# A change to a kernel

A Trainium2 kernel in Tile. Each change is traced through the code before it is run; then its result is given, and at the end why.

## The inputs

From the reference program:

~~~python
D_MODEL = 2048
BATCH = 1
SEQ = 256
DEPTH = 2
N_A_LAYERS = DEPTH // 2
N_B_LAYERS = DEPTH - N_A_LAYERS
RWKV_HEAD_DIM = 64
RWKV_HEADS = D_MODEL // RWKV_HEAD_DIM
DECAY_LORA = max(32, int(round(1.8 * D_MODEL ** 0.5 / 32)) * 32)
AAA_LORA = max(32, int(round(1.8 * D_MODEL ** 0.5 / 32)) * 32)
GATE_LORA = max(32, int(round(0.6 * D_MODEL ** 0.8 / 32)) * 32)
N_MIX = 6
GN_EPS = 64e-5
L2_EPS = 1e-12
HEAD_DIM = 64
N_Q_HEADS = D_MODEL // HEAD_DIM
N_KV_HEADS = max(1, N_Q_HEADS // 8)
Q_PER_KV = N_Q_HEADS // N_KV_HEADS
WINDOW = 128
BLOCK = 128
ROPE_THETA = 10000.0
D_FF = 4 * D_MODEL
RMS_EPS = 1e-6
kernel_name = "yoco_rwkv7_swa_sink_hybrid"
_drawn_inputs = setup_inputs
def setup_inputs(seed: int = 0) -> dict:
    key = jax.random.key(seed)
    ks = list(jax.random.split(key, 40))
    f32 = jnp.float32
    nxt = lambda: ks.pop()
    nrm = lambda shape, scale: jax.random.normal(nxt(), shape, f32) * scale
    D, nA, nB = D_MODEL, N_A_LAYERS, N_B_LAYERS
    H, N = RWKV_HEADS, RWKV_HEAD_DIM
    return {
        "x": nrm((BATCH, SEQ, D), 1.0),
        "a_norm": 1.0 + nrm((nA, D), 0.02),
        "a_mix": jax.random.uniform(nxt(), (nA, N_MIX, D), f32),
        "a_w_rkv": nrm((nA, 3, D, D), D ** -0.5),
        "a_w0": jax.random.uniform(nxt(), (nA, D), f32, -6.0, 0.0),
        "a_w1": nrm((nA, D, DECAY_LORA), D ** -0.5),
        "a_w2": nrm((nA, DECAY_LORA, D), 0.1 * DECAY_LORA ** -0.5),
        "a_a0": nrm((nA, D), 0.5),
        "a_a1": nrm((nA, D, AAA_LORA), D ** -0.5),
        "a_a2": nrm((nA, AAA_LORA, D), 0.1 * AAA_LORA ** -0.5),
        "a_g1": nrm((nA, D, GATE_LORA), D ** -0.5),
        "a_g2": nrm((nA, GATE_LORA, D), GATE_LORA ** -0.5),
        "a_k_k": 0.85 + nrm((nA, D), 0.05),
        "a_k_a": 1.0 + nrm((nA, D), 0.05),
        "a_r_k": nrm((nA, H, N), 0.1),
        "a_ln_x_w": 1.0 + nrm((nA, D), 0.02),
        "a_ln_x_b": nrm((nA, D), 0.02),
        "a_w_out": nrm((nA, D, D), D ** -0.5),
        "mlp_norm": 1.0 + nrm((DEPTH, D), 0.02),
        "mlp_w_up": nrm((DEPTH, D, D_FF), D ** -0.5),
        "mlp_w_down": nrm((DEPTH, D_FF, D), D_FF ** -0.5),
        "kv_norm": 1.0 + nrm((D,), 0.02),
        "w_kv": nrm((D, 2 * N_KV_HEADS * HEAD_DIM), D ** -0.5),
        "k_norm": 1.0 + nrm((HEAD_DIM,), 0.02),
        "b_norm": 1.0 + nrm((nB, D), 0.02),
        "b_w_q": nrm((nB, D, N_Q_HEADS * HEAD_DIM), D ** -0.5),
        "b_q_norm": 1.0 + nrm((nB, HEAD_DIM), 0.02),
        "b_sinks": nrm((nB, N_Q_HEADS), 0.5),
        "b_w_o": nrm((nB, N_Q_HEADS * HEAD_DIM, D), (N_Q_HEADS * HEAD_DIM) ** -0.5),
    }
def setup_inputs(seed=0):
    import zlib
    import numpy as np
    out = dict(_drawn_inputs(seed))
    spreads = {}
    factors = {'a_norm': 2.826,
     'a_w1': 8.0,
     'a_w2': 8.0,
     'a_k_k': 2.78,
     'a_ln_x_w': 5.281,
     'a_ln_x_b': 5.145,
     'kv_norm': 8.0,
     'k_norm': 8.0,
     'b_norm': 8.0,
     'b_q_norm': 8.0,
     'b_sinks': 64.0}
    for name, (base, spread) in spreads.items():
        noise = np.random.default_rng([zlib.crc32(name.encode()), seed]).standard_normal(out[name].shape)
        drawn = base * np.exp(spread * noise) if base else spread * noise
        out[name] = __import__('jax').numpy.asarray(drawn.astype(out[name].dtype))
    for name, factor in factors.items():
        out[name] = (out[name] * factor).astype(out[name].dtype)
    return out
~~~

## The kernel

This version passes the check below. Parts that the changes do not touch are left out, as marked.

~~~python
import math
from collections import deque
from itertools import chain
from contextlib import ExitStack
import numpy as np
import concourse.bass as bass
import concourse.tile as tile
from concourse import mybir
F32 = mybir.dt.float32
F32R = mybir.dt.float32r
AF = mybir.ActivationFunctionType
ALU = mybir.AluOpType
AX = mybir.AxisListType
P = 128
T = 256
D = 2048
KT = D // P
NPAIR = 16
NCH = 4
FF = 8192
RMS_EPS = 1e-6
GN_EPS = 64e-5
EM = math.exp(-0.5)
NXA, NXB = 32, 16
F0 = 0.6
F1 = (3.5, 1.5, 2.5, 2.0, 2.0)
FM = 1.2
FS = 1.3
SIDE = 1.2
PH, PR = 6, (5, 8)
PB = dict(acc=2, ps=2, mg=2, y=1, gn=1)
WB = dict(rv=3, bt=2, st=2, sv=2, ta=2, sq=2, ei=2, nr=2, mk=2)
VECS = ["a_norm", "mix0", "mix1", "mix2", "mix3", "mix4", "mix5", "w0", "a0", "k_k", "k_a", "r_k",
        "ln_w", "ln_b", "mlp_norm0", "kv_norm", "b_norm", "mlp_norm1"]
VI = {n: i for i, n in enumerate(VECS)}
def _consts():
    c = {}
    p = np.arange(P)
    c["ident"] = np.eye(P)
    c["hsel"] = p[:, None] // 64 == np.arange(2)[None, :]
    c["bones"] = (p[:, None] // 64 == p[None, :] // 64).astype(np.float32)
    s = p[:, None] % 64
    t = np.arange(64)[None, :]
    c["msc"] = np.concatenate([s <= t, s < t], axis=1)
    c["strict"] = s < t
    c["i64"] = s == t
    for b in (16, 32):
        c[f"off{b}"] = (s // (2 * b) == t // (2 * b)) & (s // b < t // b)
    sm = np.ones((P, NCH, 65))
    sm[:, :, 0] = 0
    c["scan"] = sm.reshape(P, -1)
    return _pack(c)
def _consts2():
    c = {}
    i = np.arange(P)[:, None]
    j = np.arange(P)[None, :]
    neg = -1e30
    own = np.where(j <= i, 0.0, neg)
    prev = np.where(j > i, 0.0, neg)
    c["amask"] = np.concatenate([own, prev, own], axis=1)
    half = 32
    inv = np.power(np.float32(10000.0), -np.arange(half, dtype=np.float32) / np.float32(half)).astype(np.float32)
    ang = np.arange(T, dtype=np.float32)[:, None] * inv[None, :]
    for nm, f in (("cos", np.cos), ("sin", np.sin)):
        v = f(ang.astype(np.float64)).astype(np.float32).reshape(2, P, half).transpose(1, 0, 2)
        c[nm] = v.reshape(P, 64)
    return _pack(c)
def _pack(c):
    at, parts, off = {}, [], 0
    for k, v in c.items():
        v = np.asarray(v, np.float32)
        at[k] = (off, v.shape[1])
        off += v.shape[1]
        parts.append(v)
    return np.ascontiguousarray(np.concatenate(parts, axis=1)), at
CST, CAT = _consts()
CST2, CAT2 = _consts2()
S1W = 7 * T + 4
def s1_views(x):
    def c3(a, w=64):
        return x[:, a:a + NCH * w].rearrange("p (c t) -> p c t", c=NCH)
    bk = x[:, 2 * T:4 * T].rearrange("p (c a t) -> p c a t", c=NCH, a=2)
    return c3(0), c3(T), bk, x[:, 4 * T:5 * T], c3(5 * T, 65), c3(6 * T + 4)
class K:
    def __init__(self, tc, d, out, stop=None, dbg=None):
        self.tc, self.nc, self.d, self.out, self.stop, self.dbg = tc, tc.nc, d, out, stop, dbg or {}
    def c(self, name):
        o, w = CAT[name]
        return self.cst[:, o:o + w]
    def c2(self, name):
        o, w = CAT2[name]
        return self.cst2[:, o:o + w]
    def vec(self, name, kt):
        i = VI[name] * KT + kt
        return self.par[:, i:i + 1]
    def xlt(self, name, dt=F32R, tag="xa"):
        shape = [P, 2, T] if dt == F32R else [P, 512]
        return self.xl.tile(shape, dt, tag=tag, bufs=NXA if tag == "xa" else NXB, name=name)
    def t2(self, tag, name):
        return self.wk.tile([P, 512], F32, tag=tag, bufs=WB[tag], name=name)
    def ps(self, name, tag="ps"):
        return self.pp.tile([P, 512], F32, tag=tag, bufs=PB[tag], name=name)
    def acc(self, name):
        self.nacc += 1
        return self.ps(name, self.acc_tags[self.nacc % len(self.acc_tags)])
    def split(self, raw, q, name):
        nc = self.nc
        src = raw[q // 2][:, (q % 2) * 512:(q % 2 + 1) * 512]
        wh = self.wsp.tile([P, 512], F32R, tag="wh", name=f"wh_{name}")
        wl = self.wsp.tile([P, 512], F32R, tag="wl", name=f"wl_{name}")
        nc.scalar.activation(wh, src, AF.Copy)
        nc.vector.tensor_tensor(wl, src, wh.bitcast(F32), ALU.subtract)
        return wh, wl
    def load(self, src, name):
        raws = []
        for a in range(0, src.shape[1], 1024):
            b = min(a + 1024, src.shape[1])
            raw = self.wraw.tile([P, 1024], F32, tag="raw", name=f"raw_{name}_{a}")
            self.nc.sync.dma_start(raw[:, :b - a], src[:, a:b])
            raws.append(raw)
        return raws
    def gemm_c(self, src, xt, name):
        nc = self.nc
        raw = self.load(src.rearrange("p k c -> p (k c)"), name)
        ps = self.acc(f"ps_{name}")
        for q in range(4):
            wh, wl = self.split(raw, q, f"{name}_{q}")
# ... lines 128 to 134 left out
    def gemm_t(self, srcs, xt, name, evac):
        nc = self.nc
        pss = [self.acc(f"ps_{name}_{t}") for t in range(2)]
        nk = 4 * len(srcs)
        for g, src in enumerate(srcs):
            raw = self.load(src.rearrange("p k c -> p (k c)"), f"{name}_{g}")
            for q in range(4):
                kb = 4 * g + q
                wh, wl = self.split(raw, q, f"{name}_{g}_{q}")
                for t in range(2):
                    tt = slice(t * P, (t + 1) * P)
                    nc.tensor.matmul(pss[t], xt[kb][:, 0, tt], wh, start=(kb == 0), stop=False)
                    nc.tensor.matmul(pss[t], xt[kb][:, 1, tt], wh, start=False, stop=False)
                    nc.tensor.matmul(pss[t], xt[kb][:, 0, tt], wl, start=False, stop=(kb == nk - 1))
        for t in range(2):
            evac(t, pss[t])
    def rsqrt(self, v, n, name):
        y = self.sm.tile([P, n], F32, tag=f"ry{n}", bufs=2, name=f"y_{name}")
        self.nc.gpsimd.tensor_tensor(y, v, self.mhalf[:, :n], ALU.pow)
        return y
    def rstd(self, h, name, vector=False):
        nc = self.nc
        ss = self.sm.tile([P, 2, 4], F32, tag="ss", name=f"ss_{name}")
        for t in range(2):
            for n in range(4):
                on_v = vector and n % 2 == 0
                junk = self.sm.tile([P, 512], mybir.dt.bfloat16, tag="junkv" if on_v else "junk", name=f"junk_{name}{t}{n}")
# ... lines 162 to 166 left out
        v = self.sm.tile([P, 2], F32, tag="ssv", name=f"v_{name}")
# ... lines 168 to 170 left out
    def rstd_row(self, rs, name):
        nc = self.nc
        ps = self.ps(f"rb_{name}")
        for t in range(2):
            dg = self.sm.tile([P, P], F32, tag="dg", name=f"dg_{name}{t}")
            nc.vector.tensor_scalar(dg, self.c("ident"), rs[:, t:t + 1], None, ALU.mult)
            nc.tensor.matmul(ps[:, t * P:(t + 1) * P], self.ones, dg, start=True, stop=True)
        rb = self.sm.tile([P, T], F32, tag="rb", name=f"rbs_{name}")
        nc.scalar.activation(rb, ps[:, :T], AF.Copy)
        return rb
    def xT(self, h, gains, name, tags, banks=("ps",)):
        nc = self.nc
        res = [[] for _ in gains]
        for g in range(KT // 2):
            ps = self.ps(f"xT_{name}{g}", banks[g % len(banks)])
            for jj in range(2):
                kt = 2 * g + jj
# ... lines 188 to 190 left out
            for jj in range(2):
                kt = 2 * g + jj
                src = ps[:, jj * T:(jj + 1) * T]
                for i, gn in enumerate(gains):
                    x = self.xlt(f"x_{name}{i}_{kt}", F32R, tags[i][kt // 8])
                    nc.scalar.activation(x[:, 0, :], src, AF.Copy, scale=self.vec(gn, kt))
                    nc.vector.scalar_tensor_tensor(x[:, 1, :], src, self.vec(gn, kt), x[:, 0, :].bitcast(F32),
                                                   ALU.mult, ALU.subtract)
                    res[i].append(x)
        return res
    def run(self):
        tc, nc, d = self.tc, self.nc, self.d
        with ExitStack() as es:
            self.cp = es.enter_context(tc.tile_pool(name="cp", bufs=1))
            self.xl = es.enter_context(tc.tile_pool(name="xl", bufs=1))
            self.wraw = es.enter_context(tc.tile_pool(name="wraw", bufs=4))
            self.wsp = es.enter_context(tc.tile_pool(name="wsp", bufs=3))
            self.cst = self.cp.tile([P, CST.shape[1]], F32, name="cst")
            self.par = self.cp.tile([P, len(VECS) * KT], F32, name="par")
            self.rowv = self.cp.tile([P, 160], F32, name="rowv")
            self.ones = self.cp.tile([P, P], F32, name="ones")
# ... lines 212 to 216 left out
            self.mhalf = self.cp.tile([P, 8], F32, name="mhalf")
            h = None
            nc.vector.memset(self.mhalf, -0.5)
            self.pp = es.enter_context(tc.tile_pool(name="pp", bufs=1, space=bass.MemoryType.PSUM))
            self.nacc = 0
            for stop, accs, part in (("rwkv", ("acc",), self.rwkv_in_order),
                                     ("mlp0", ("acc", "mg"), lambda h: self.mlp(h, 0, "xa", "xb")),
                                     ("attn", ("acc",), self.attention),
                                     (None, ("acc", "mg"), lambda h: self.mlp(h, 1, "xb", "xa"))):
                self.acc_tags = accs
                with tc.tile_pool(name=f"sm{stop}", bufs=1) as self.sm:
                    h = part(h)
# ... lines 229 to 231 left out
    def store(self, h):
        for t in range(2):
            for n in range(4):
                self.nc.sync.dma_start(self.out[t * P:(t + 1) * P, n * 512:(n + 1) * 512], h[t][n])
    def load_h(self, name, eng):
        h = [[None] * 4 for _ in range(2)]
        for n in range(4):
            for t in range(2):
                h[t][n] = self.xlt(f"{name}{t}{n}", F32)
                eng[t].dma_start(h[t][n], self.d["x"][t * P:(t + 1) * P, n * 512:(n + 1) * 512])
        return h
    def rwkv_in_order(self, h):
        with self.tc.manual_schedule(engines={mybir.EngineType.PE}):
            return self.rwkv()
    def fill(self, us):
        self.due = max(self.due, -2.0) + us
        while self.due > 0 and self.queue:
            c = next(self.queue[0], None)
            if c is None:
                self.queue.popleft()
            else:
                self.due -= c
                self.sdue += c
            while self.sdue > SIDE and self.side:
                self.side.popleft()()
                self.sdue -= SIDE
        if not self.queue:
            self.due = 0.0
    def drain(self, gen):
        for _ in gen:
            pass
    def product(self, src, xt, name, done, bank="acc"):
        nc = self.nc
        src = src.rearrange("p k c -> p (k c)")
        ps = self.ps(f"ps_{name}", bank)
        for q in range(4):
            if q % 2 == 0:
                raw = self.load(src[:, 512 * q:512 * q + 1024], f"{name}_{q}")
            wh, wl = self.split(raw, q % 2, f"{name}_{q}")
            for j in range(4):
# ... lines 272 to 276 left out
                if kt == KT - 1:
                    done(ps)
                yield 0.32
    def rwkv(self):
        tc, nc, d = self.tc, self.nc, self.d
        with ExitStack() as es:
            wk = es.enter_context(tc.tile_pool(name="wk", bufs=1))
            dr = es.enter_context(tc.tile_pool(name="dr", bufs=1, space=bass.MemoryType.DRAM))
            self.wk = wk
            self.queue, self.due, self.ob = deque(), 0.0, {}
            self.side, self.sdue = deque(), 0.0
            self.sp = [dr.tile([2, P, S1W - T], F32, name=f"sp{c}") for c in range(NPAIR // 2)]
            self.za = [dr.tile([64, 32, 64], F32, name=f"za{i}") for i in range(2)]
            self.zx = [dr.tile([4, 32, 32, 64], F32, name=f"zx{i}") for i in range(2)]
            hv = self.cp.tile([P, 4 * KT], F32, name="hv")
            def pv(name):
                i = VI[name] * KT
                return self.par[:, i:i + KT]
            nc.vector.tensor_scalar(hv[:, 0:16], pv("w0"), 0.5, None, ALU.mult)
            nc.vector.tensor_scalar(hv[:, 16:32], pv("a0"), 0.5, None, ALU.mult)
            nc.vector.tensor_scalar(hv[:, 32:48], pv("k_a"), 0.5, None, ALU.mult)
# ... lines 298 to 301 left out
            xn = [None] * KT
            banks = ("acc", "acc", "mg", "mg", "ps", "ps", "y", "gn")
            xps = []
            for g in range(KT // 2):
# ... lines 306 to 312 left out
                for jj in range(2):
                    kt = 2 * g + jj
                    for t in range(2):
                        nc.tensor.transpose(ps[:, jj * T + t * P:jj * T + (t + 1) * P],
                                            x[t][kt // 4][:, (kt % 4) * P:(kt % 4 + 1) * P], self.c("ident"))
                xps.append(ps)
            def lerp(i, kt, dst):
                nc.vector.scalar_tensor_tensor(dst, xn[kt][:, T:], self.vec(f"mix{i}", kt), xn[kt][:, :T],
                                               ALU.mult, ALU.add)
            def lerp_pool(i, kt, dst):
                nc.scalar.activation(dst, xn[kt][:, T:], AF.Copy, scale=self.vec(f"mix{i}", kt))
                nc.gpsimd.tensor_tensor(dst, dst, xn[kt][:, :T], ALU.add)
            def lerp_hl(i, nm, kt, f):
                lf = wk.tile([P, T], F32, tag="lf", bufs=2, name=f"lf{nm}{kt}")
                f(i, kt, lf)
                o = self.xlt(f"l{nm}{kt}")
                nc.scalar.activation(o[:, 0, :], lf, AF.Copy)
                nc.vector.tensor_tensor(o[:, 1, :], lf, o[:, 0, :].bitcast(F32), ALU.subtract)
                return o
            def key_done(s):
                ks = self.t2("rv", f"k_{s}").rearrange("p (j t) -> p j t", j=2)
                return ks, [lambda ps, j=j: self.join(ks[:, j], ps, f"k{2 * s + j}") for j in range(2)]
# ... lines 335 to 337 left out
            for s in range(2):
                kss[s], done = key_done(s)
                for j in range(2):
                    first.append(self.product(d["wrkv"][1, 2 * s + j], xk, f"k{2 * s + j}", done[j], ("acc", "mg")[s]))
            for q in range(4):
                for kt in range(4 * q, 4 * q + 4):
# ... lines 344 to 350 left out
                for gen in first:
                    for j in range(4):
                        next(gen)
            for gen in first:
                self.drain(gen)
            def lora1(i, wname, m, nm, bank, lf_, tags, lfs=None):
                per = 1024 // m // 4 * 4
                groups = [(a, min(a + P, m)) for a in range(0, m, P)]
                ps = self.ps(f"ps_{nm}", bank)
                pss = [ps[:, T * j:T * j + T] for j in range(len(groups))]
                lfs = {} if lfs is None else lfs
                for kt in range(KT):
                    if kt % per == 0:
                        raw = self.load(d[wname][:, kt:kt + per, :].rearrange("p k c -> p (k c)"), f"{nm}{kt}")[0]
                    for k in range(kt, min(kt + 4, KT)):
                        if k not in lfs:
                            lfs[k] = self.t2(tags[k % len(tags)], f"lf{nm}{k}")[:, :T]
                            lf_(i, k, lfs[k])
                    lf = lfs[kt]
                    o = (kt % per) * m
                    for (a, b), ps in zip(groups, pss):
                        nc.tensor.matmul(ps[:b - a], raw[:, o + a:o + b], lf, start=(kt == 0 and a == 0),
                                         stop=(kt == KT - 1), skip_group_check=True)
                    if kt == KT - 1:
                        lora_out[nm] = pss
                    yield 0.43 * len(groups)
            lora_out = {}
            hw = wk.tile([96, T], F32, name="hw")
            ha = wk.tile([96, T], F32, name="ha")
            self.hw, self.ha = hw, ha
            lw_, la_ = (lora1(3, "w1", 96, "w1", "ps", lerp_pool, ("st", "bt")),
                        lora1(4, "a1", 96, "a1", "ps", lerp, ("sv", "mk")))
            for _ in zip(lw_, la_):
                pass
            self.drain(la_)
            nc.scalar.activation(hw, lora_out["w1"][0][:96], AF.Tanh)
            nc.scalar.activation(ha, lora_out["a1"][0][:96], AF.Copy)
            lfg, gt = {}, {}
            def lerp_g(kt):
                if kt % 2 == 0:
                    gt[kt // 2] = self.xlt(f"lg{kt // 2}", F32)
                lfg[kt] = gt[kt // 2][:, kt % 2 * T:kt % 2 * T + T]
                lerp_pool(5, kt, lfg[kt])
            def g_lora():
                yield from lora1(5, "g1", 256, "g1", "acc", None, (), lfg)
                sg = wk.tile([P, 2, T], F32, name="sg")
                for j, gp in enumerate(lora_out["g1"]):
                    nc.scalar.activation(sg[:, j, :], gp, AF.Tanh, scale=0.5)
                nc.vector.tensor_scalar(sg, sg, 0.5, 0.5, ALU.mult, ALU.add)
                self.sg = sg
            def take(gen, n):
                for _ in range(n):
                    c = next(gen, None)
                    if c is None:
                        return
                    yield c
            gl = g_lora()
            zero = self.t2("ei", "zero")
            tc.keep_in_program_order(nc.gpsimd.memset(zero, 0.0))
            for z in self.zx:
                for q in range(4):
                    nc.sync.dma_start(z.rearrange("b r q t -> (b r q t)").rearrange("(a p t) -> a p t", a=4, p=P)[q], zero)
            xr, xv = [None] * KT, [None] * KT
            rvs = {}
            def rv_product(p, i):
                if p not in rvs:
                    rvs[p] = self.t2("rv", f"rv{p}")
                dst = rvs[p][:, :T] if i == 0 else rvs[p][:, T:]
                nm = ("r", "v")[i // 2]
                yield from self.product(d["wrkv"][i, p], (xr, xv)[i // 2], f"{nm}{p}",
                                        lambda ps: self.join(dst, ps, f"{nm}{p}"))
            side = self.key_low(0)
            ats = {}
            merge = chain.from_iterable(self.merges(c, ats) for c in range(8))
            for s in range(8):
                if s < 6:
                    kss[s + 2], done = key_done(s + 2)
                    for j in range(2):
                        self.queue.append(self.product(d["wrkv"][1, 2 * s + 4 + j], xk, f"k{2 * s + 4 + j}", done[j]))
                else:
                    self.queue.append(rv_product(s - 6, 0))
                    self.queue.append(take(gl, (8, 9)[s - 6]))
                if s == 0:
                    for kt in range(KT):
                        self.side.append(lambda kt=kt: xr.__setitem__(kt, lerp_hl(0, "r", kt, lerp)))
                if s == 6:
                    for kt in range(KT):
                        self.side.append(lambda kt=kt: lerp_g(kt))
                    for kt in range(4):
                        self.side.popleft()()
                    for kt in range(KT):
                        self.side.append(lambda kt=kt: xv.__setitem__(kt, lerp_hl(2, "v", kt, lerp_pool)))
                ks = kss.pop(s)
                side2 = self.key_norm(2 * s, ks, side)
                self.fill(F1[0])
                side3 = self.key_mid(2 * s, ks, side2)
                self.fill(F1[1])
                if s > 3:
                    next(merge)
                self.fill(F1[2])
                self.key_high(2 * s, side3, ats)
                if s > 3:
                    next(merge)
                if s < 7:
                    side = self.key_low(2 * s + 2)
                self.fill(F1[3])
                if s > 2:
                    next(merge)
                self.fill(F1[4])
                if s > 2:
                    next(merge)
                self.fill(100.0)
                if s % 2:
                    with tc.high_priority():
                        self.substitute(s // 2)
            stream = deque([(0, 2), (1, 2)] + [(p, i) for p in range(2, NPAIR) for i in (0, 2)])
            zs = []
            h = [[None] * 4 for _ in range(2)]
            ready = set()
            def products():
                while stream:
                    p, i = stream.popleft()
                    yield from rv_product(p, i)
                    if i == 2:
                        ready.add(p)
            def need(p):
                while p not in ready:
                    next(gp, None)
            gp = products()
            self.queue.append(gp)
            def merge_steps(n):
                for _ in range(n):
                    next(merge)
                    self.fill(FM)
            while self.side:
                self.side.popleft()()
            merge_steps(6)
            need(0)
            st = {0: self.prep_load(0)}
            for _ in self.prep(0, rvs[0], st[0]):
                self.fill(1.0)
            wo = {}
            def wo0():
                yield from self.wout_part(0, zs, wo)
            for p in range(NPAIR):
                if p in (1, 2):
                    merge_steps(4)
                if p == 13:
                    self.queue.append(wo0())
                extra = deque([(2, self.bonus(p, rvs[p], st[p]))])
                if p > 0:
                    extra.append((PH, self.post_pe(p - 1, post, zs)))
                if p + 1 < NPAIR:
                    st[p + 1] = self.prep_load(p + 1)
                    need(p + 1)
                    pr = self.prep(p + 1, rvs[p + 1], st[p + 1])
                    extra = deque(sorted([*extra, *((k, pr) for k in PR)], key=lambda e: e[0]))
                left = len(stream) * 5.1 + 18.0
                hop = [0]
                target = (left / (NPAIR - p) + 4.0) / 11
                def hopf():
                    hop[0] += 1
                    t = target
                    while extra and extra[0][0] <= hop[0]:
                        g = extra.popleft()[1]
                        t -= next(g, 0.0)
                    if t > 0:
                        self.fill(t)
                yps = self.chain(p, st.pop(p), hopf)
                while extra:
                    next(extra.popleft()[1], None)
                post = self.post(p, yps, self.ob[p])
            self.acc_tags = ("mg",)
            w1 = self.wout_part(1, zs, wo)
            for _ in range(8):
                next(w1)
            self.drain(self.post_pe(NPAIR - 1, post, zs))
            self.fill(100.0)
            self.drain(w1)
            def evac_n(n):
                def evac(t, ps):
                    xr = self.t2("rv", f"xr{t}{n}")
                    nc.scalar.dma_start(xr, d["x"][t * P:(t + 1) * P, n * 512:(n + 1) * 512])
                    h[t][n] = self.xlt(f"h{t}{n}", F32, "xa")
                    nc.vector.tensor_tensor(h[t][n], xr, ps, ALU.add)
                return evac
            for n in range(2):
                for t in range(2):
                    evac_n(n)(t, wo[n][t])
            self.acc_tags = ("acc", "mg")
            for n in range(2, 4):
                self.gemm_t([d["wout"][g, n] for g in range(4)], zs, f"wo{n}", evac_n(n))
            return h
    def wout_part(self, n, zs, out):
        nc, d = self.nc, self.d
        pss = [self.acc(f"ps_wo{n}_{t}") for t in range(2)]
        out[n] = pss
        for g in range(4):
            raw = self.load(d["wout"][g, n].rearrange("p k c -> p (k c)"), f"wo{n}_{g}")
            for q in range(4):
                kb = 4 * g + q
                wh, wl = self.split(raw, q, f"wo{n}_{g}_{q}")
                while len(zs) <= kb:
                    yield 100.0
                for t in range(2):
                    tt = slice(t * P, (t + 1) * P)
                    nc.tensor.matmul(pss[t], zs[kb][:, 0, tt], wh, start=(kb == 0), stop=False)
                    nc.tensor.matmul(pss[t], zs[kb][:, 1, tt], wh, start=False, stop=False)
                    nc.tensor.matmul(pss[t], zs[kb][:, 0, tt], wl, start=False, stop=(kb == KT - 1))
                    yield 0.64
    def join(self, dst, ps, name):
        nc = self.nc
        lo = self.wk.tile([P, T], F32, tag="lo", bufs=2, name=f"lo_{name}")
        nc.scalar.activation(lo, ps[:, T:], AF.Copy)
        nc.vector.tensor_tensor(dst, ps[:, :T], lo, ALU.add)
    def pair2(self, tag, name):
        return self.t2(tag, name).rearrange("p (j t) -> p j t", j=2)
    def key_low(self, p):
        nc, d, wk = self.nc, self.d, self.wk
        J = range(2)
        pd = wk.tile([P, 2, NCH, 65], F32, tag="pd", bufs=1, name=f"pd{p}")
        nc.gpsimd.memset(pd[:, :, :, 0:1], 0.0)
        ta = self.pair2("ta", f"ta{p}")
        for j in J:
            q = p + j
            lw = wk.tile([P, 2 * P], F32, tag="lw", bufs=2, name=f"lw2_{q}")[:96]
            nc.scalar.dma_start(lw, d["wa2"][q].rearrange("k a c -> k (a c)"))
            ps = self.ps(f"wa{q}")
            nc.tensor.matmul(ps[:, :T], lw[:, :P], self.hw, start=True, stop=True)
            nc.tensor.matmul(ps[:, T:], lw[:, P:], self.ha, start=True, stop=True)
            nc.scalar.activation(pd[:, j, :, 1:], self.c4(ps[:, :T]), AF.Tanh, bias=self.hv[:, q:q + 1], scale=0.5)
            nc.scalar.activation(ta[:, j], ps[:, T:], AF.Tanh, bias=self.hv[:, 16 + q:17 + q], scale=0.5)
        nc.vector.tensor_scalar(pd[:, :, :, 1:], pd[:, :, :, 1:], 1.0, None, ALU.add)
        for j in J:
            x = pd[:, j].rearrange("p c t -> p (c t)")
            nc.vector.tensor_tensor_scan(x, self.c("scan"), x, 0.0, ALU.mult, ALU.add)
        return pd, ta
    def c4(self, x):
        return x.rearrange("p (c t) -> p c t", c=NCH)
    def key_norm(self, p, k, side):
        nc = self.nc
        J = range(2)
        pd, ta = side
        sq = self.pair2("sq", f"sq{p}")
        for j in J:
            nc.scalar.activation(sq[:, j], k[:, j], AF.Square, scale=self.vec("k_k", p + j))
        self.fill(FS)
        pn = self.ps(f"ss{p}", "y")
        for t in range(2):
            for j in J:
                o = (t * 2 + j) * 2
                nc.tensor.matmul(pn[:, o:o + 2], sq[:, j, t * P:(t + 1) * P], self.c("hsel"), start=True, stop=True)
        v8 = self.sm.tile([P, 8], F32, tag="v8", bufs=2, name=f"v8_{p}")
        nc.vector.tensor_scalar(v8, pn[:, :8], 1e-24, None, ALU.max)
        rn = self.rsqrt(v8, 8, f"kn{p}")
        R = self.t2("nr", f"R{p}").rearrange("p (a h e) -> p a h e", a=4, h=2)
        nc.scalar.activation(R.rearrange("p a h e -> p (a h) e"), rn.unsqueeze(2).broadcast_to([P, 8, 64]), AF.Copy,
                             scale=-1.0)
        S1 = [self.wk.tile([P, S1W], F32, tag="S1", bufs=2, name=f"S1_{p + j}") for j in J]
        V = [s1_views(x) for x in S1]
        for j in J:
            nc.scalar.activation(V[j][4], pd[:, j], AF.Exp, scale=-0.5 * EM)
        Ei = self.pair2("ei", f"ei{p}")
        nc.scalar.activation(Ei.rearrange("p j (c t) -> p j c t", c=NCH), pd[:, :, :, 1:], AF.Exp, scale=0.5 * EM)
        for j in J:
            kp = V[j][3]
            nc.gpsimd.tensor_scalar(kp, ta[:, j], self.hv[:, 32 + p + j:33 + p + j],
                                    self.hv[:, 48 + p + j:49 + p + j], ALU.mult, ALU.add)
            nc.gpsimd.tensor_tensor(kp, k[:, j], kp, ALU.mult)
            for h, sl in enumerate((slice(0, 64), slice(64, 128))):
                nc.gpsimd.tensor_tensor(V[j][2][sl, :, 1 - h, :], self.c4(kp)[sl], self.c4(Ei[:, j])[sl], ALU.mult)
        return R, S1, V, ta, Ei, sq
    def key_mid(self, p, k, side):
        nc = self.nc
        J = range(2)
        R, S1, V, ta, Ei, sq = side
        pb = self.ps(f"nb{p}", "gn").rearrange("p (j t) -> p j t", j=2)
        for t in range(2):
            for j in J:
                nc.tensor.transpose(pb[:, j, t * P:(t + 1) * P], R[:, t * 2 + j].rearrange("p h e -> p (h e)"),
                                    self.c("ident"))
# ... lines 632 to 643 left out
    def key_high(self, p, V, ats):
        nc, wk = self.nc, self.wk
        H = [slice(0, 64), slice(64, 128)]
        for j in range(2):
            q = p + j
            _, A, BK, _, _, _ = V[j]
# ... lines 650 to 653 left out
            AT = wk.tile([P, NCH, 64], F32, tag="t1", bufs=10, name=f"AT{q}")
# ... lines 655 to 681 left out
    def merges(self, c, ats):
        nc = self.nc
        H = [slice(0, 64), slice(64, 128)]
        g, i0 = c // 2, c % 2 * 2
        def two(tag, nm):
            x = self.t2(tag, f"{nm}{c}")
            return x, x.rearrange("p (i c t) -> p i c t", i=2, c=NCH)
        tx, ty = ("st", "bt") if c < 5 else ("sq", "nr")
        X, XT = two(tx, "X"), two(tx, "XT")
# ... lines 691 to 696 left out
        for b in (16, 32):
            o = two("mk", f"mk{b}_")
            for i in range(2):
                nc.gpsimd.tensor_tensor(o[1][:, i], ats[2 * c + i],
                                        self.c(f"off{b}").unsqueeze(1).broadcast_to([P, NCH, 64]), ALU.mult)
            off.append(o[1])
        def mm(nm, L, R):
            ps = self.ps(f"{nm}{c}", "mg")
            p4 = ps.rearrange("p (i c t) -> p i c t", i=2, c=NCH)
            for i in range(2):
                for k in range(NCH):
                    for h in range(2):
                        nc.tensor.matmul(p4[H[h], i, k, :], L[H[h], i, k, :], R[H[h], i, k, :], start=True, stop=True)
            return ps
        YX, YT = two(ty, "YX"), two(ty, "YT")
        Q = two("sv", "Q16")
        nc.scalar.activation(Q[0], mm("p16_", off[0], X[1]), AF.Copy)
        yield 1.3
        nc.vector.tensor_tensor(YX[0], mm("x16_", XT[1], Q[1]), X[0], ALU.add)
        nc.vector.tensor_tensor(YT[0], mm("xt16_", Q[1], XT[1]), XT[0], ALU.add)
        yield 2.6
        Q = two("sv", "Q32")
        nc.scalar.activation(Q[0], mm("p32_", off[1], YX[1]), AF.Copy)
        yield 1.3
        nc.vector.tensor_tensor(YT[0], mm("xt32_", Q[1], YT[1]), YT[0], ALU.add)
        nc.sync.dma_start(self.sp[c][:, :, S1W - 2 * T:].rearrange("i p t -> p i t"),
                          YT[0].rearrange("p (i t) -> p i t", i=2))
        yield 1.3
    def prep_load(self, p):
        S1 = self.wk.tile([P, S1W], F32, tag="S1", bufs=2, name=f"S1b_{p}")
        self.nc.sync.dma_start(S1[:, T:], self.sp[p // 2][p % 2])
        return {"S1": S1}
    def prep(self, p, rv, st):
        nc, wk = self.nc, self.wk
        S1 = st["S1"]
        R, A, BK, kp, E, XT = s1_views(S1)
        RA = S1[:, :2 * T].rearrange("p (a c t) -> p c a t", a=2, c=NCH)
        H = [slice(0, 64), slice(64, 128)]
        r, v = rv[:, :T], rv[:, T:]
        nc.vector.tensor_tensor(R, self.c4(r), E[:, :, 1:], ALU.mult)
        SC = [[None] * NCH for _ in range(2)]
        msc = self.c("msc")
        pss = [self.ps(f"sc{p}{h}").rearrange("p (c t) -> p c t", c=NCH) for h in range(2)]
        for c in range(NCH):
            for h in range(2):
                nc.tensor.matmul(pss[h][:, c, :], BK[H[h], c].rearrange("p a t -> p (a t)"), RA[H[h], c],
                                 start=True, stop=True)
        for a in (0, 2):
            for h in range(2):
                x = wk.tile([P, 2, P], F32, tag="t1", bufs=10, name=f"SC{p}{h}{a}")
                nc.vector.tensor_tensor(x, pss[h][:, a:a + 2], msc.unsqueeze(1).broadcast_to([P, 2, P]), ALU.mult)
                nc.gpsimd.tensor_copy(x[H[h], :, 64:], A[H[h], a:a + 2])
                SC[h][a], SC[h][a + 1] = x[:, 0], x[:, 1]
        yield 1.75
        kr = [H[1], H[0]]
        idh = [self.c("ident")[x, x] for x in H]
        ST = self.t2("st", f"ST{p}").rearrange("p (c h t) -> p c h t", c=NCH, h=2)
        SV = self.t2("sv", f"SV{p}").rearrange("p (c h t) -> p c h t", c=NCH, h=2)
        BT = self.t2("bt", f"BT{p}").rearrange("p (h c t) -> p h c t", c=NCH, h=2)
        pss = [self.ps(f"bt{p}{h}").rearrange("p (c t) -> p c t", t=64) for h in range(2)]
        for c in range(NCH):
            for h in range(2):
                nc.tensor.transpose(pss[h][:, c, :], BK[H[h], c].rearrange("p a t -> p (a t)"), idh[h])
            nc.tensor.transpose(pss[0][:, 4 + c, :], rv[H[0], T - 64 + 64 * c:T + 64 + 64 * c], idh[0])
            nc.tensor.transpose(pss[1][:64, 4 + c, :], v[H[1], 64 * c:64 * c + 64], idh[1])
        for h in range(2):
            nc.scalar.activation(ST[kr[h], :, h, :], pss[h][kr[h], 4:8, :], AF.Copy)
            nc.scalar.activation(BT[:, h], pss[h][:, :4, :], AF.Copy)
            nc.gpsimd.tensor_copy(SV[kr[h], :, h, :], ST[kr[h], :, h, :])
        st.update(R=R, E=E, XT=XT, SC=SC, ST=ST, SV=SV, BT=BT)
        yield 0.9
    def bonus(self, p, rv, st):
        nc = self.nc
        r, v = rv[:, :T], rv[:, T:]
        ob = self.t2("ei", f"ob{p}")
        self.ob[p] = ob
        bv = ob[:, T:]
        nc.vector.scalar_tensor_tensor(bv, r, self.vec("r_k", p), s1_views(st["S1"])[3], ALU.mult, ALU.mult)
        bps = self.ps(f"bon{p}")
        nc.tensor.matmul(bps[:, :T], self.c("bones"), bv, start=True, stop=True)
        nc.vector.tensor_tensor(bv, bps[:, :T], v, ALU.mult)
        yield 0.43
    def chain(self, p, st, hop):
        nc, wk = self.nc, self.wk
        H = [slice(0, 64), slice(64, 128)]
        kr = [H[1], H[0]]
        R, E, XT, SC, ST, SV, BT = (st[n] for n in ("R", "E", "XT", "SC", "ST", "SV", "BT"))
        yps = self.ps(f"y{p}", "y")
        for c in range(NCH):
            first = c == 0
            g = self.ps(f"g{p}{c}", "mg")
            for h in range(2):
                if first:
                    nc.tensor.matmul(g[H[h], :64], SC[h][c][kr[h], 64:], SV[kr[h], c, h, :], start=True, stop=True)
                else:
                    nc.tensor.matmul(g[H[h], :64], SC[h][c][:, 64:], SV[:, c, h, :], start=True, stop=True)
            G = wk.tile([P, 64], F32, tag="G", bufs=2, name=f"G{p}{c}")
            nc.vector.tensor_copy(G, g[:, :64])
            ys = [yps[H[h], c * 64:(c + 1) * 64] for h in range(2)]
            if not first:
                for h in range(2):
                    nc.tensor.matmul(ys[h], R[H[h], c, :], SV[H[h], c, h, :], start=True, stop=False)
            hop()
            sap = self.ps(f"sa{p}{c}", "mg")
            for h in range(2):
                nc.tensor.matmul(sap[H[h], :64], XT[H[h], c, :], G[H[h]], start=True, stop=True)
            nc.vector.tensor_copy(ST[H[0], c, 0, :], sap[H[0], :64])
            nc.vector.tensor_copy(ST[H[1], c, 1, :], sap[H[1], :64])
            hop()
            if c < NCH - 1:
                sp = self.ps(f"sp{p}{c}", "mg")
                for h in range(2):
                    nc.tensor.matmul(sp[H[h], :64], BT[:, h, c, :], ST[:, c, h, :], start=True, stop=True)
                for h in range(2):
                    eC = E[H[h], c, 64:65]
                    Sn = SV[H[h], c + 1, h, :]
                    if first:
                        nc.vector.tensor_scalar(Sn, sp[H[h], :64], eC, None, ALU.mult)
                    else:
                        nc.vector.scalar_tensor_tensor(Sn, sp[H[h], :64], eC, Se[H[h]], ALU.mult, ALU.add)
                if c < NCH - 2:
                    Se = wk.tile([P, 64], F32, tag="Se", bufs=2, name=f"Se{p}{c}")
                    for h in range(2):
                        nc.gpsimd.tensor_scalar(Se[H[h]], SV[H[h], c + 1, h, :], E[H[h], c + 1, 64:65], None, ALU.mult)
            for h in range(2):
                nc.tensor.matmul(ys[h], SC[h][c][:, :64], ST[:, c, h, :], start=first, stop=True)
            if c < NCH - 1:
                hop()
        return yps
    def post(self, p, yps, ob):
        nc, wk = self.nc, self.wk
        y3 = self.c4(yps[:, :T])
        mu = wk.tile([P, NCH], F32, tag="mu", name=f"mu{p}")
        nc.vector.tensor_reduce(mu, y3, AX.X, ALU.add)
        nc.vector.tensor_scalar(mu, mu, 1.0 / 64, None, ALU.mult)
        ya = self.t2("ta", f"y{p}").rearrange("p (a c t) -> p a c t", a=2, c=NCH)
        yc, ysq = ya[:, 0], ya[:, 1]
        nc.vector.tensor_tensor(yc, y3, mu.unsqueeze(2).broadcast_to([P, NCH, 64]), ALU.subtract)
        nc.gpsimd.tensor_tensor(ysq, yc, yc, ALU.mult)
        var = wk.tile([P, NCH], F32, tag="var", name=f"var{p}")
        nc.vector.tensor_reduce(var, ysq, AX.X, ALU.add)
        nc.vector.tensor_scalar(var, var, 1.0 / 64, GN_EPS, ALU.mult, ALU.add)
        ry = self.rsqrt(var, NCH, f"gn{p}")
        nc.vector.tensor_tensor(yc, yc, ry.unsqueeze(2).broadcast_to([P, NCH, 64]), ALU.mult)
        lg = wk.tile([P, 2 * P], F32, tag="lw", bufs=2, name=f"lg2_{p}")
        nc.scalar.dma_start(lg, self.d["g2"][p].rearrange("p a c -> p (a c)"))
        return yc, lg, ob
    def post_pe(self, p, post, zs):
        nc = self.nc
        yc, lg, ob = post
        H = [slice(0, 64), slice(64, 128)]
        o, bv = ob[:, :T], ob[:, T:]
        ps = self.ps(f"yt{p}", "gn")
        yt, gp = ps[:, :T], ps[:, T:]
        for j in range(2):
            nc.tensor.matmul(gp, lg[:, j * P:(j + 1) * P], self.sg[:, j, :], start=(j == 0), stop=(j == 1))
        for c in range(NCH):
            for h in range(2):
                nc.tensor.matmul(yt[H[h], c * 64:(c + 1) * 64], yc[H[h], c, :], self.c("ident")[H[h], H[h]],
                                 start=True, stop=True)
        nc.scalar.activation(o, yt, AF.Identity, bias=self.vec("ln_b", p), scale=self.vec("ln_w", p))
        nc.gpsimd.tensor_tensor(o, o, bv, ALU.add)
        nc.vector.tensor_tensor(o, gp, o, ALU.mult)
        zt = self.xlt(f"z_{p}", F32R, "xb")
        nc.scalar.activation(zt[:, 0, :], o, AF.Copy)
        nc.vector.tensor_tensor(zt[:, 1, :], o, zt[:, 0, :].bitcast(F32), ALU.subtract)
        zs.append(zt)
        yield 1.8
    def mlp(self, h, layer, xtag, htag):
        tc, nc, d = self.tc, self.nc, self.d
        with ExitStack() as es:
            mp = es.enter_context(tc.tile_pool(name=f"mlp{layer}", bufs=3))
            xt = self.xT(h, [f"mlp_norm{layer}"], f"m{layer}", [(xtag, xtag)])[0]
            rb = self.rstd_row(self.rstd(h, f"m{layer}"), f"m{layer}")
            for c in range(4):
                hid = []
                for f in range(16):
                    ff = 16 * c + f
                    ps = self.gemm_c(d["up"][layer, ff], xt, f"u{layer}_{ff}")
                    u = mp.tile([P, T], F32, tag="u", name=f"u{layer}_{ff}")
                    w = mp.tile([P, T], F32, tag="w", name=f"w{layer}_{ff}")
# ... lines 878 to 883 left out
                    nc.gpsimd.tensor_tensor(hx[:, 1, :], w, hx[:, 0, :].bitcast(F32), ALU.subtract)
                    hid.append(hx)
                for n in range(4):
                    def evac(t, ps, n=n):
                        nc.vector.tensor_tensor(h[t][n], h[t][n], ps, ALU.add)
                    self.gemm_t([d["down"][layer, 4 * c + g, n] for g in range(4)], hid, f"d{layer}_{c}{n}", evac)
        return h
    def attention(self, h):
        tc, nc, d = self.tc, self.nc, self.d
        with ExitStack() as es:
            ap = es.enter_context(tc.tile_pool(name="ap", bufs=1))
            a2 = es.enter_context(tc.tile_pool(name="a2", bufs=2))
            self.cst2 = ap.tile([P, CST2.shape[1]], F32, name="cst2")
# ... lines 897 to 900 left out
            for nm, o in (("k", 0), ("q", 64)):
                g = self.rowv[:, o:o + 64]
                for t in range(2):
                    cs = self.c2("cos")[:, t * 32:(t + 1) * 32]
                    sn = self.c2("sin")[:, t * 32:(t + 1) * 32]
                    tb = ap.tile([P, 2, 64], F32, name=f"tab_{nm}{t}")
# ... lines 907 to 911 left out
            def norm_rope(src, nh, t, nm, dst, name):
                sq = a2.tile([P, 512], F32, tag="sq", name=f"sq_{name}")[:, :nh * 64]
                s3 = src.rearrange("p (h e) -> p h e", e=64)
                nc.scalar.activation(sq, src, AF.Square)
                v = self.sm.tile([P, nh], F32, tag=f"qv{nh}", bufs=2, name=f"qv_{name}")
# ... lines 917 to 928 left out
            vs = [ap.tile([P, T], F32, name=f"v_{t}") for t in range(2)]
            kT = [ap.tile([P, T], F32, name=f"kT_{g}") for g in range(4)]
            def kv_evac(t, ps):
                kv = a2.tile([P, 512], F32, tag="q", name=f"k_{t}")
                k = kv[:, :T]
                nc.scalar.activation(k, ps[:, :T], AF.Copy, scale=rs[:, t:t + 1])
                nc.scalar.activation(vs[t], ps[:, T:], AF.Copy, scale=rs[:, t:t + 1])
                kd = a2.tile([P, 4, 2, 64], F32, tag="qr", name=f"kd_{t}")
                norm_rope(k, 4, t, "k", [kd[:, :, 0, :], kd[:, :, 1, :]], f"k{t}")
                ps = self.ps(f"kT{t}", "y")
                for g in range(4):
                    nc.tensor.transpose(ps[:, g * P:(g + 1) * P], kd[:, g].rearrange("p a e -> p (a e)"), self.c("ident"))
                for g in range(4):
                    nc.scalar.activation(kT[g][:, t * P:(t + 1) * P], ps[:, g * P:(g + 1) * P], AF.Copy)
# ... lines 943 to 945 left out
            def project(n):
                qT = a2.tile([P, 4, T], F32, tag="qT", bufs=3, name=f"qT{n}")
                def q_evac(t, ps):
                    q = a2.tile([P, 512], F32, tag="q", name=f"q{n}{t}")
                    nc.scalar.activation(q, ps, AF.Copy, scale=rs[:, t:t + 1])
                    qr = a2.tile([P, 512], F32, tag="qr", name=f"qr{n}{t}")
                    norm_rope(q, 8, t, "q", [qr.rearrange("p (h e) -> p h e", e=64)], f"q{n}{t}")
                    ps = self.ps(f"qT{n}{t}", "y")
                    for j in range(4):
                        nc.tensor.transpose(ps[:, j * P:(j + 1) * P], qr[:, j * P:(j + 1) * P], self.c("ident"))
                    nc.scalar.activation(qT[:, :, t * P:(t + 1) * P], ps.rearrange("p (j t) -> p j t", j=4), AF.Copy)
                self.gemm_t([d["wq"][g, n] for g in range(4)], xq, f"q{n}", q_evac)
                qTs.append(qT)
            def attend(n):
                for j in range(4):
# ... lines 961 to 970 left out
                    nc.vector.tensor_tensor(x[:, 1, :], ops[:, :T], x[:, 0, :].bitcast(F32), ALU.subtract)
                    oT.append(x)
            project(0)
            for n in range(4):
# ... lines 975 to 977 left out
            for n in range(4):
                def evac(t, ps, n=n):
                    nc.vector.tensor_tensor(h[t][n], h[t][n], ps, ALU.add)
                self.gemm_t([d["wo"][g, n] for g in range(4)], oT, f"o{n}", evac)
        return h
    def softmax(self, a2, qT, kT, a):
        nc = self.nc
        sl = (slice(0, P), slice(P, 384))
        mx, ng, den, es = (self.sm.tile([P, 2, 2], F32, tag=n, bufs=2, name=f"{n}{a}")
# ... lines 987 to 990 left out
        for i in range(2):
# ... lines 992 to 995 left out
            s = a2.tile([P, 384], F32, tag="s", bufs=4, name=f"s{a + i}")
            for t in range(2):
                nc.vector.tensor_tensor_reduce(s[:, sl[t]], ps[:, sl[t]], am[:, sl[t]], 0.125, sink[:, i:i + 1],
                                               ALU.add, ALU.max, mx[:, i, t:t + 1])
            ss.append(s)
        nc.vector.tensor_scalar(ng, mx, -1.0, None, ALU.mult)
        nc.vector.tensor_tensor(es, sink.unsqueeze(2).broadcast_to([P, 2, 2]), mx, ALU.subtract)
# ... lines 1003 to 1010 left out
        for i in range(2):
            for t in range(2):
                nc.vector.tensor_scalar(ss[i][:, sl[t]], ss[i][:, sl[t]], den[:, i, t:t + 1], None, ALU.mult)
            pt = self.ps(f"pt{a + i}", "mg")
            for k in range(3):
                nc.tensor.transpose(pt[:, k * P:(k + 1) * P], ss[i][:, k * P:(k + 1) * P], self.c("ident"))
            r = a2.tile([P, 384], F32, tag="pt", bufs=4, name=f"pts{a + i}")
            nc.scalar.activation(r, pt[:, :384], AF.Copy)
            res.append(r)
        return res
def _layout(i):
# ... lines 1022 to 1026 left out
    r = {"x": ac(a["x"].reshape(T, D)), "cst": CST, "cst2": CST2}
    r["par"] = ac(np.stack(vec).reshape(len(VECS), KT, P).transpose(2, 0, 1).reshape(P, -1))
    row = np.concatenate([a["k_norm"], a["b_q_norm"][0], a["b_sinks"][0]])
    r["rowv"] = ac(np.broadcast_to(row, (P, row.size)))
    for n, k in (("w1", "a_w1"), ("a1", "a_a1"), ("g1", "a_g1")):
        w = a[k][0]
        r[n] = ac(w.reshape(KT, P, -1).transpose(1, 0, 2))
# ... lines 1034 to 1036 left out
    def cols(w):
        n, k, m = w.shape
        return ac(w.reshape(n, KT, P, m // P, P).transpose(0, 3, 2, 1, 4))
    def rows(w):
        k, m = w.shape[-2:]
        w = w.reshape(-1, k // 512, 4, P, m // 512, 512).transpose(0, 1, 4, 3, 2, 5)
        return ac(w)
    r["wrkv"] = cols(a["a_w_rkv"][0])
    r["up"] = cols(a["mlp_w_up"])
    r["down"] = rows(a["mlp_w_down"])
    for n, k in (("wout", "a_w_out"), ("wq", "b_w_q"), ("wo", "b_w_o")):
        r[n] = rows(a[k])[0]
    r["wkv"] = rows(a["w_kv"])[0]
    return r
def build(arrays, stop=None):
    import concourse.bacc as bacc
    nc = bacc.Bacc("TRN2", target_bir_lowering=False, num_devices=1)
    d = {n: nc.dram_tensor(f"in_{n}", list(a.shape), F32, kind="ExternalInput").ap() for n, a in arrays.items()}
    out = nc.dram_tensor("out_0", (T, D), F32, kind="ExternalOutput").ap()
    with tile.TileContext(nc, schedule_with_timeline_sim=True) as tc:
        K(tc, d, out, stop).run()
    return nc
def kernel(**inputs):
    from concourse.bass_utils import run_bass_kernel_spmd
    arrays = _layout(inputs)
    nc = build(arrays)
    r = run_bass_kernel_spmd(nc, [{f"in_{n}": a for n, a in arrays.items()}], core_ids=[0])
    return r.results[0]["out_0"].reshape(1, T, D)
~~~

## The check

Each version is built for the chip and then run in the instruction-level simulator with its race detector on. The run must end, and the outputs must be finite and agree with the reference within bounds. A version can fail by a data race, a semaphore race, a deadlock, NaN or inf, wrong values, a read of memory that it has not written, or a refusal by the build. The simulator fills memory that was never written with NaN and refuses most reads of bytes that still belong to an earlier tile. Tile gives a tile its slot at its first write; tiles of one tag take their slots in the order in which the code first writes them, while other ready work may be reordered; a deadlock over slots is found when the kernel is built. The race detector takes semaphore waits and drains, with what follows from them, as order. Queue order serves between TensorE's matmuls and transposes, except in the row-tile case below; on another engine it does not order a compute instruction's write after an earlier compute instruction's read, whatever the distance. It also counts as data races, when nothing orders them, two engines on one PSUM bank and 32-partition quadrant, reads included; two matmuls from different row tiles of one tiling mode into one bank and quadrant; and two Pool instructions in which different Q7 cores both read or both write the same 16 partitions, the cores being counted from each operand's start partition. A wait on an engine's compute instruction covers its earlier compute instructions. Most reads of SBUF or PSUM bytes last written under another tensor's name are refused, padding included.

## Change 1, to the kernel above

~~~diff
--- before.py
+++ after.py
@@ -27,6 +27,7 @@
 FM = 1.2
 FS = 1.3
 SIDE = 1.2
+LW = 26.0
 PH, PR = 6, (5, 8)
 PB = dict(acc=2, ps=2, mg=2, y=1, gn=1)
 WB = dict(rv=3, bt=2, st=2, sv=2, ta=2, sq=2, ei=2, nr=2, mk=2)
@@ -490,13 +491,15 @@
             for _ in self.prep(0, rvs[0], st[0]):
                 self.fill(1.0)
             wo = {}
-            def wo0():
-                yield from self.wout_part(0, zs, wo)
+            w0, w1 = self.wout_part(0, zs, wo, "acc"), self.wout_part(1, zs, wo, "ps")
+            def start(w):
+                self.queue.append(take(w, 28))
+                yield 0.0
             for p in range(NPAIR):
                 if p in (1, 2):
                     merge_steps(4)
                 if p == 13:
-                    self.queue.append(wo0())
+                    self.queue.append(take(w0, 28))
                 extra = deque([(2, self.bonus(p, rvs[p], st[p]))])
                 if p > 0:
                     extra.append((PH, self.post_pe(p - 1, post, zs)))
@@ -505,7 +508,9 @@
                     need(p + 1)
                     pr = self.prep(p + 1, rvs[p + 1], st[p + 1])
                     extra = deque(sorted([*extra, *((k, pr) for k in PR)], key=lambda e: e[0]))
-                left = len(stream) * 5.1 + 18.0
+                left = len(stream) * 5.1 + LW
+                if p == NPAIR - 1:
+                    extra.insert(1, (2, start(w1)))
                 hop = [0]
                 target = (left / (NPAIR - p) + 4.0) / 11
                 def hopf():
@@ -520,13 +525,11 @@
                 while extra:
                     next(extra.popleft()[1], None)
                 post = self.post(p, yps, self.ob[p])
-            self.acc_tags = ("mg",)
-            w1 = self.wout_part(1, zs, wo)
-            for _ in range(8):
-                next(w1)
+            self.fill(100.0)
             self.drain(self.post_pe(NPAIR - 1, post, zs))
-            self.fill(100.0)
-            self.drain(w1)
+            for _ in range(2):
+                for w in (w0, w1):
+                    self.drain(take(w, 2))
             def evac_n(n):
                 def evac(t, ps):
                     xr = self.t2("rv", f"xr{t}{n}")
@@ -541,9 +544,9 @@
             for n in range(2, 4):
                 self.gemm_t([d["wout"][g, n] for g in range(4)], zs, f"wo{n}", evac_n(n))
             return h
-    def wout_part(self, n, zs, out):
+    def wout_part(self, n, zs, out, bank):
         nc, d = self.nc, self.d
-        pss = [self.acc(f"ps_wo{n}_{t}") for t in range(2)]
+        pss = [self.ps(f"ps_wo{n}_{t}", bank) for t in range(2)]
         out[n] = pss
         for g in range(4):
             raw = self.load(d["wout"][g, n].rearrange("p k c -> p (k c)"), f"wo{n}_{g}")
~~~

### Trace

1. The hunks in order.
- `LW = 26.0` replaces 18.0 in `left`; touches only the `fill` budget.
- `w0` (tag "acc") and `w1` (tag "ps") are created before the loop; `start(w)` queues `take(w, 28)`.
- At p == 13 the queue gets `take(w0, 28)` instead of the whole generator.
- At p == 15 `start(w1)` is inserted at index 1 of `extra`.
- The tail: `fill(100.0)` now precedes `post_pe(15)`, then four `take(w, 2)` drains, w0, w1, w0, w1. The "mg" setting and eight `next(w1)` go.
- `wout_part` takes its two PSUM tiles from `self.ps(..., bank)`. Tags touched: "acc", "ps" (2 slots each), "raw" (4 slots), "wh"/"wl" (3 slots each).

2. Yield count in `wout_part`. Each kb yields twice (t = 0, 1), 32 in all, plus `yield 100.0` each time `len(zs) <= kb`. The split for kb is written before that wait. With no wait, 28 yields are kb 0..13, and 28 + 2 + 2 = 32 ends on the matmul with `stop=(kb == KT - 1)`. A waiting yield counts against `take`, so each one leaves a generator one step short. Does any occur?

3. Growth of `zs`. `post_pe(p - 1)` runs in chain p at hop PH = 6. Entering iteration 13, `len(zs)` = 12; it becomes 13 at hop 6 of chain 13, 14 at hop 6 of chain 14, 15 at hop 6 of chain 15. A chain has 3+3+3+2 = 11 hops. w0 waits if it reaches kb 12 (after 24 yields) before hop 6 of chain 13, or kb 13 (after 26 yields) before hop 6 of chain 14.

4. Queue at p = 13. `need(14)` runs `gp` until `ready.add(14)`; the same `next` continues the `while stream` loop, pops (15, 0) and takes one yield. `stream` holds (15, 2): left = 5.1 + 26 = 31.1, target = (31.1/3 + 4)/11 = 1.306. `gp` still has 15 + 16 = 31 yields of 0.32, 9.92 in all, if `product` yields once per kt as printed. Budget in chain 13: 11 × 1.306 = 14.37, less bonus 0.43 at hop 2; at hop 5 prep costs 1.75, at hop 6 post_pe 1.8, so t ≤ 0 and both fills are skipped; hop 8 gives 1.306 − 0.9. Total: 9 × 1.306 − 0.43 − 0.9 = 10.42. `gp` takes 9.92, and w0 gets about 0.5, one or two yields. `due` carries at worst −2.0, which only lowers this. kb 12 is far off.

5. p = 14. `ready` holds 15 or `need(15)` finishes it. left = 26, target = (13 + 4)/11 = 1.545. Hops 1 to 4 give 4 × 1.545 − 0.43 = 5.75, about 9 yields; hop 5 is skipped (1.75 > 1.545), hop 6 too. So w0 stands near yield 11 when `zs` reaches 14. Hops 7 to 11 add 5 × 1.545 − 0.9 = 6.8, about 11 yields, near 22. With 14 entries in `zs`, kb 12 and 13 pass without a wait. No 100.0 is consumed by w0.

6. p = 15. target = (26 + 4)/11 = 2.727. Hop 1 gives w0 about four yields, hop 2 queues w1 and gives 2.3. w0's `take` ends at 28 and is popped without advancing w0 further. w1 starts at hop 2 or 3. `len(zs)` ≥ 14 throughout, so its 28 yields (kb 0..13, 17.9 units) never wait; `fill(100.0)` completes them.

7. Tag "ps" held by w1 from its first matmul until `evac_n(1)`. Both slots are taken. Who else asks for "ps" in that span? `bonus(15)` is at index 0 of `extra`, runs before `start(w1)` in the same hop, and writes its matmul and reader `tensor_tensor(bv, bps[:, :T], v, ...)` before its yield. No `prep` exists at p = 15 (`p + 1 < NPAIR` fails). `chain` uses "y" and "mg", `post_pe` "gn", the later `gemm_t` "acc" and "mg". The earlier "ps" tiles (`bt15*`, `bon15`) have readers written before w1's matmuls, depending on nothing of w1. The slots come free without a cycle.

8. Tag "acc" for w0. Its first matmul comes after `gp` left the queue, so v15's product has had `done(ps)` written. `self.acc` with `acc_tags = ("acc",)` gave the same tag before; the readers in `join` free both slots.

9. Tag "raw", 4 slots. `load` of 2048 columns makes two tiles per g. w0's g = 3 load makes tiles A0 (q 0, 1) and A1 (q 2, 3). After yield 28, A0's splits are written; A1 waits for splits q = 2, 3 in the tail. w1 then loads eight tiles, g 0..3, through the three other slots. Is A1's slot demanded? Tile allocates slots of a tag from a free pool, with release after all accessors, so w1's tiles cycle through freed slots. Each w1 pair is released by its own splits on ScalarE and VectorE. At most A1 plus two tiles of w1 must be live: 3 ≤ 4. In the tail A1 and w1's B1 are live, two slots.

10. Tags "wh"/"wl", 3 slots, first writes in code order: w0 kb13, w1 kb0..13, w0 kb14, w1 kb14, w0 kb15, w1 kb15. A `take` stops after t = 1 of a kb, so every split's matmuls are written before the next split. PE is held in program order by `manual_schedule`; each slot is freed by matmuls earlier in that order than those that need it. The split of A1 q = 2 is ordered after w1's kb13 write, which needs w1's g = 3 load, which step 9 serves without A1's slot.

11. Tail. After `post_pe(15)`, `len(zs)` = 16. w0 kb14, w1 kb14, w0 kb15, w1 kb15, two yields each, no waits. Both groups get all 16 × 3 matmuls per t, `start` at kb 0 only. The four accumulators are four live tiles in separate banks, so no `start=True` elsewhere clears their bits; the Trainium skill's page "PSUM — Partial Sum Buffer" limits that clearing to the bank written. `wo[0]`, `wo[1]` are set before `evac_n` reads them.

12. `fill(100.0)` before `post_pe(15)`: w1's matmuls read `zs[0..13]` and need ScalarE/VectorE splits, none depending on `post_pe`. `post(15)` holds "ta" and "lw" tiles that w1 does not request.

13. Pacing at earlier p. A larger `left` lets `gp` run further ahead. Tag "rv" has 3 slots. At p = 0 left ≈ 27 × 5.1 + 26, so target rises by 8/16/11 = 0.045 per hop; at p = 12 by 0.18 per hop. Per iteration the budget is left/(16 − p) + 4 − about 4.9 of extras, plus little from skips: about (10.2 × remaining pairs + 26)/(16 − p). After `need(p+1)`, remaining pairs are about 14 − p: p = 12 gives (15.3 + 26)/4 = 10.3, p = 8 gives (56 + 26)/8 = 10.3, near one pair (10.2). So chain p writes rv(p+2), at most a start on p+3. rv(p+3) needs rv(p)'s slot, whose last reader `bonus(p)` is written at hop 2, long before. That closes without a cycle.

14. The lines of `product` that issue matmuls are left out; the count of 16 yields rests on the printed loop.

15. Forecast. No waiting yield is swallowed, with a margin of over ten yields. The riskiest new access is w1 holding both "ps" slots, closed by `extra.insert(1, ...)` placing it after `bonus`, and the long-lived A1 raw tile, served by the four-slot pool. A slot deadlock is the remaining possibility; a pass is expected.

Verdict before the run: it passes the check (chance of passing: 82 in 100).

### Result

The version passed the check.

## Why change 1 passed

A near version deadlocked:

~~~text
DeadlockException: Deadlock detected!
Tile xr01_8182 (needed by I-8183, InstDMACopy from kernel.py::533) is waiting for a slot of tag 'rv' of pool 'wk' (bufs=3); all of that tag's slots are held by rv15_7119, xr00_8174, xr10_8178.
Tile wh_wo1_1_0_7923 (needed by I-7925, InstActivation from kernel.py::112) is waiting for a slot of tag 'wh' of pool 'wsp' (bufs=3); all of that tag's slots are held by wh_wo1_0_1_7869, wh_wo1_0_2_7889, wh_wo1_0_3_7899.
Tile bon15_7883 (needed by I-7884, InstMatmult from kernel.py::776) is waiting for a slot of tag 'ps' of pool 'pp' (bufs=2); all of that tag's slots are held by ps_wo1_0_7853, ps_wo1_1_7854.
[cut]
~~~

From that version to this one:

~~~diff
--- before.py
+++ after.py
@@ -493,4 +493,7 @@
             wo = {}
             w0, w1 = self.wout_part(0, zs, wo, "acc"), self.wout_part(1, zs, wo, "ps")
+            def start(w):
+                self.queue.append(take(w, 28))
+                yield 0.0
             for p in range(NPAIR):
                 if p in (1, 2):
@@ -507,4 +510,6 @@
                     extra = deque(sorted([*extra, *((k, pr) for k in PR)], key=lambda e: e[0]))
                 left = len(stream) * 5.1 + LW
+                if p == NPAIR - 1:
+                    extra.insert(1, (2, start(w1)))
                 hop = [0]
                 target = (left / (NPAIR - p) + 4.0) / 11
@@ -520,6 +525,4 @@
                 while extra:
                     next(extra.popleft()[1], None)
-                if p == NPAIR - 2:
-                    self.queue.append(take(w1, 28))
                 post = self.post(p, yps, self.ob[p])
             self.fill(100.0)
~~~

The easiest break is `w1` on tag "ps", which has two slots (`ps=2`). `wout_part(1, zs, wo, "ps")` takes both at its first matmuls and holds them until `evac_n(1)`, after kb 15. The deciding rule, from the code and the message: no other "ps" tile may be first written in that span if the holders' release waits on it. The last other user is `bps = self.ps(f"bon{p}")` in `bonus(15)`. `extra.insert(1, (2, start(w1)))` puts `start(w1)` behind `bonus` at hop 2, so the `bon15` matmul and its reader are written before `w1` is queued; p = 15 has no `prep`.

The near version queued `take(w1, 28)` at `p == NPAIR - 2`. `w1` began before hop 2 of chain 15, and the message shows `bon15_7883` waiting for "ps" held by `ps_wo1_0_7853` and `ps_wo1_1_7854`. These free only after kb 15, which reads `zs[15]` from `post_pe(15)`, which adds `bv` from `bonus(15)`: a cycle. With PE in program order, later `wo1` matmuls likely stall behind I-7884, which would explain the "wh" line; `rv15_7119` likely stays held since `bonus` reads it. A slot deadlock is found while building, so that version gives no program. The pass settles nothing about the chip (not run).

The trace in hindsight. Step 7 decided it: `bonus(15)` precedes `start(w1)` in hop 2, the order whose loss deadlocked the near version. Step 5 is false in "near 22" and step 6 in "Hop 1 gives w0 about four yields": the two versions agree up to the end of chain 14, and the message numbers `wh_wo1_0_1_7869` before `bon15_7883`, so in the near version hop 1, whose 2.727 buys at most five yields of 0.64, finished w0 and took w1 into kb 1; w0 had at most two yields left. The error begins in steps 4 and 13, which put `gp` just past `need(p + 1)` and leave out the fills of `merge_steps`. Summed from p = 0 with 16 yields a product, `gp` runs further ahead: chains in the middle of the loop already write into rv(p+3), `stream` is empty at p = 13, and w0 stands near yield 7 after chain 13 and near 16, not 11, when `zs` reaches 14. The conclusions of these steps stand: no yield waits, rv(p+3) is first written after `bonus(p)`, and w1 starts at hop 2, behind `bonus`. Steps 4, 5 and 13 rested on the 16 yields of the partly left-out `product`, step 9 on free-pool slot choice. The pass settles the slot-deadlock doubt and that no waiting yield cut `w0` or `w1` short.

To carry over. When a long accumulation is moved onto a PSUM tag and takes all its slots, list every tile of that tag first written while it is open. Check that none feeds the accumulation's last matmul and, with PE in program order, that none is first written by PE ahead of it.
